# A change to a kernel

A Trainium2 kernel in raw Bass. Each change is traced through the code before it is run; then its result is given, and at the end why.

## The inputs

From the reference program:

~~~python
D_MODEL = 1024
BATCH = 1
SEQ = 512
DEPTH = 2
N_MIXERS = 2
HEAD_DIM = 64
A_Q_HEADS = 12
A_KV_HEADS = 4
A_GROUP = A_Q_HEADS // A_KV_HEADS
WINDOW = 128
BLOCK = 128
SPAN = BLOCK + 2 * WINDOW
B_HEADS = 12
GRID_W = 64
NB_ROWS_MAX = 8
NB_COLS = 16
MEM_HEADS = 4
MEM_LEN = 256
N_BUCKETS = 32
MAX_DISTANCE = 128
D_FF = -(-8 * D_MODEL // (3 * 256)) * 256
RMS_EPS = 1e-6
A_IN = (A_Q_HEADS + 2 * A_KV_HEADS + MEM_HEADS) * HEAD_DIM
B_IN = (3 * B_HEADS + MEM_HEADS) * HEAD_DIM
MIX_WIDTH = (A_Q_HEADS + MEM_HEADS) * HEAD_DIM
NEG = -1e30
DEPTH_2 = 1
CHUNK = 64
RWKV_HEAD_DIM = 64
RWKV_WIDTH = D_MODEL
RWKV_HEADS = RWKV_WIDTH // RWKV_HEAD_DIM
CONV_WIDTH = D_MODEL
CONV_KERNEL = 31
DECAY_LORA = D_MODEL // 16
A_LORA = D_MODEL // 16
V_LORA = D_MODEL // 32
G_LORA = D_MODEL // 8
D_FF_2 = -(-8 * D_MODEL // (3 * 256)) * 256
N_IN_COLS = 3 * RWKV_WIDTH + 2 * CONV_WIDTH + 2 * D_MODEL
LN_EPS = 1e-5
GN_EPS = 64e-5
_drawn_inputs = setup_inputs
def setup_inputs(seed=0):
    out = dict(first_inputs(seed))
    for name, value in second_inputs(seed + 1).items():
        if name != "x":
            out[name + "_2"] = value
    return out
def setup_inputs(seed=0):
    import zlib
    import numpy as np
    out = dict(_drawn_inputs(seed))
    spreads = {}
    factors = {'sink_a': 8.0,
     'post_ffn_norm_2': 3.04,
     'decay_w1_2': 3.373,
     'decay_w2_2': 3.676,
     'gn_w_2': 4.063,
     'gn_b_2': 48.262,
     'conv_b_2': 8.0,
     'conv_ln_b_2': 36.916,
     'conv_ln_w_2': 5.798}
    for name, (base, spread) in spreads.items():
        noise = np.random.default_rng([zlib.crc32(name.encode()), seed]).standard_normal(out[name].shape)
        drawn = base * np.exp(spread * noise) if base else spread * noise
        out[name] = __import__('jax').numpy.asarray(drawn.astype(out[name].dtype))
    for name, factor in factors.items():
        out[name] = (out[name] * factor).astype(out[name].dtype)
    return out
~~~

## The kernel

This version passes the check below. Parts that the changes do not touch are left out, as marked.

~~~python
import numpy as np
import concourse.bass as bass
from concourse import mybir
from contextlib import ExitStack
P = 128
D = 1024
KD = D // P
TOK = 512
NT = TOK // P
HD = 64
HEADS = 12
KV_HEADS = 4
# ... lines 13 to 17 left out
RH = D // HD
C = 64
NC = TOK // C
TAPS = 31
EPS_RMS, EPS_LN, EPS_GN = 1e-6, 1e-5, 64e-5
# ... lines 23 to 25 left out
GRID_R, GRID_C = 8, 64
# ... lines 27 to 37 left out
def constants():
    c = {}
    c["ident"] = np.eye(P, dtype=np.float32)
    e = np.zeros((P, NT, NT), np.float32)
    for j in range(NT):
        e[:, j, j] = 1.0
    c["quarter_sum"] = e
    s = np.zeros((NT, NT, P), np.float32)
# ... lines 46 to 59 stand in the diff
    far = np.maximum(np.abs(n), 1).astype(np.float32)
    large = exact + (np.log(far / np.float32(exact)).astype(np.float32) / np.float32(np.log(128 / exact))
                     * np.float32(half - exact)).astype(np.int32)
    large = np.minimum(large, half - 1)
    bucket = np.where(n < 0, half, 0) + np.where(np.abs(n) < exact, np.abs(n), large)
    hot = np.zeros((32, 512), np.float32)
    hot[bucket, np.arange(512)] = 1.0
# ... lines 67 to 94 left out
M_STRICT, M_INCL, M_UP, M_LOW, M_EYE = 0, 1, 2, 3, 9
class Panel:
    def __init__(self, src, kc, scale=None, split=False):
        self.src, self.kc, self.scale, self.split = src, kc, scale, split
# ... lines 99 to 102 left out
def build(nc, t, out, scratch):
# ... lines 104 to 107 left out
    with ctx:
# ... lines 109 to 112 left out
        sg = Signals()
        base = 16512
        cursor = [base]
        def at(name, shape, offset, dt=f32):
            return nc.alloc_sbuf_tensor_at(name, shape, dt, offset=offset)
        def take(name, shape, dt=f32):
            n = 4 * int(np.prod(shape[1:]))
            o = cursor[0]
            cursor[0] = o + (n + 31) // 32 * 32
            return at(name, shape, o, dt)
# ... lines 123 to 129 stand in the diff
        sinks = take("sinks", [P, HEADS])
        q4 = take("q4", [NT, 3, P])
        spread_off = cursor[0]
        spread_s = take("spread_s", [P, TOK])
        row_max = take("row_max", [P, 4])
        row_sum = take("row_sum", [P, 2, 8])
        decay_end = take("decay_end", [P, KD, NC])
# ... lines 137 to 143 stand in the diff
        x_off = cursor[0]
        x_res = take("x_res", [P, KD, TOK])
        raw = take("raw", [P, 4, 11, P])
        w_hi = [take(f"w_hi{i}", [P, 11, P], f32r) for i in range(2)]
        w_lo = [take(f"w_lo{i}", [P, 11, P], f32r) for i in range(2)]
        h_off = cursor[0]
        h_hi = take("h_hi", [P, KD, TOK], f32r)
# ... lines 151 to 153 left out
        big = cursor[0]
        unit = 16384
# ... lines 156 to 162 left out
        q_wide = at("q_wide", [P, 2, KD, TOK], h_off)
# ... lines 164 to 186 left out
        u_r, u_k, u_v, u_w, u_kk, u_b = (at(f"u_{n}", [P, KD, TOK], big + i * unit)
# ... lines 188 to 195 left out
        wk["bk"] = at("wk_bk", [P, 2, RH, C], x_off)
        wk["tri"] = at("wk_tri", [P, RH, C], x_off + 8192)
        wk["z"] = at("wk_z", [P, RH, C], x_off + 12288)
        wk["uv"] = at("wk_uv", [P, 2, RH, C], big + 3 * unit)
        wk["xx"] = at("wk_xx", [P, RH, C], big + 3 * unit + 8192)
# ... lines 201 to 209 stand in the diff
        end = max(ro, ffo + 8192, so + 12288 + 3072)
        assert end <= nc.sbuf_usable_end, (end, nc.sbuf_usable_end)
        ps = ctx.enter_context(nc.psum_tensor("ps", [P, 8, 512], f32))
        def vec(name, c, i=0):
            v = (V0[name] + i) * KD + c
            return vecs[:, v:v + 1]
# ... lines 216 to 261 left out
        for scaled in (0, 1):
            l.panels.append(Panel((t["decay_w1_2"][0].rearrange("(k p) n -> p k n", p=P),
                                   t["a_1_2"][0].rearrange("(k p) n -> p k n", p=P)), KD,
                                  scale=("wa" if scaled else None), split=True))
# ... lines 266 to 364 left out
        def parts(kind, half, i, bank):
            hs = slice(8 * half, 8 * half + 8)
            src = ps[:, bank, :].rearrange("p (h n) -> p h n", n=C)
# ... lines 368 to 400 left out
            i += cnt
        taps_rows = t["conv_dw_2"][0].rearrange("v (c p) -> (v c) p", p=P)
# ... lines 403 to 409 stand in the diff
        def scale_by_decay(dve, c):
            dve.wait_ge(sg["decay"], 3 * (c + 1))
            d = tmp[2 * (c % 2)]
# ... lines 413 to 421 stand in the diff
            n_rpb = rp.shape[1]
            sp.dma_start(rp, bass.AP(t["rpb"].tensor, t["rpb"].offset, [[0, 16], [1, n_rpb]])
                         ).then_inc(sg["rpb_copied"], 16)
            for p, pan in enumerate(panels):
# ... lines 426 to 440 left out
                if pan.split:
                    sp.dma_start(dst[:, :, 0:64], pan.src[0]).then_inc(loaded[p % 4], 16)
                    sp.dma_start(dst[:, :, 64:128], pan.src[1]).then_inc(loaded[p % 4], 16)
                else:
                    sp.dma_start(dst, pan.src).then_inc(loaded[p % 4], 16)
# ... lines 446 to 450 left out
        def _(pool):
            nxt = [0]
            def split_lo(upto):
                while nxt[0] < min(upto, len(panels)):
# ... lines 455 to 467 left out
                    src, hi, lo = raw[:, p % 4, 0:pan.kc, :], w_hi[p % 2][:, 0:pan.kc, :], w_lo[p % 2][:, 0:pan.kc, :]
                    nc.gpsimd.tensor_tensor(lo, src, hi.bitcast(f32), ALU.subtract).then_inc(lo_done, 1)
# ... lines 470 to 484 left out
            def attention(layer):
# ... lines 486 to 492 left out
                        nc.gpsimd.tensor_copy(score[:, i % 4, w:w + 1], ul[i]["sink"]).then_inc(sg["sink_put"], 1)
# ... lines 494 to 500 stand in the diff
                    freed(pool, g)
# ... lines 502 to 506 left out
            def add_residual(name, src):
# ... lines 508 to 520 left out
            attention(1)
# ... lines 522 to 528 stand in the diff
            for n in ("lora", "conv_in"):
# ... lines 530 to 539 left out
            for c in range(KD):
                split_lo(L["conv_out"].p0 + c + 2)
                if c >= 2:
                    freed(pool, L["conv_out"].g0 + c - 2)
                pool.dma_start(gate_t[c % 2], scratch["z"][KD + c]).then_inc(sg[f"zc_in{c % 2}"], 16)
                if c >= 1:
                    freed(pool, L["conv_out"].g0 + c - 1)
                    pool.dma_start(scratch["conv"][c - 1], z_t[(c - 1) % 2]).then_inc(sg[f"conv_part_out{(c - 1) % 2}"], 16)
            freed(pool, L["conv_out"].g0 + KD - 1)
# ... lines 549 to 564 stand in the diff
                for half in range(2):
                    half_out(pool, "labT", j, half)
                    for cb in range(2):
                        w = wk["lab_eye"][side(cb), half::2, C * cb:C * cb + C]
                        ins = nc.gpsimd.tensor_tensor(w, w, masks[side(cb), M_EYE:M_EYE + 1, :].broadcast_to([64, 8, C]), ALU.add)
                    ins.then_inc(sg["lab_eye"], 1)
                pool.wait_ge(sg["lab_eye"], 2 * j + 2)
                for half in range(2):
                    for cb in range(2):
                        b = (side(cb), slice(8 * half, 8 * half + 8), slice(C * cb, C * cb + C))
                        ins = nc.gpsimd.tensor_tensor(wk["triT"][b], wk["lab_eye"][b],
                                                      masks[side(cb), M_UP:M_UP + 1, :].broadcast_to([64, 8, C]), ALU.mult)
                    ins.then_inc(sg["triT_first"], 1)
# ... lines 578 to 584 stand in the diff
                pool.wait_ge(sg[f"conv_part_out{par}"], 16 * KD // 2)
            for c in range(KD):
                pool.dma_start(u_kk[:, c, :], scratch["z"][c]).then_inc(sg["merge_in"], 16)
                pool.dma_start(u_b[:, c, :], scratch["conv"][c]).then_inc(sg["merge_in"], 16)
# ... lines 589 to 595 left out
        def _(act):
# ... lines 597 to 599 left out
            def link(ins):
                own[0] += 1
                ins.then_inc(sg["act_own"], 1)
                act.wait_ge(sg["act_own"], own[0])
            def split_hi(upto):
                while nxt[0] < min(upto, len(panels)):
# ... lines 606 to 613 left out
                    nc.scalar.activation(w_hi[p % 2][:, 0:pan.kc, :], raw[:, p % 4, 0:pan.kc, :],
                                         ACT.Copy).then_inc(hi_done, 1)
# ... lines 616 to 624 left out
            def copy_out(name, dst, scale=1.0):
                for i, b in groups(name):
                    nc.scalar.activation(dst(i), ps[:, b, 0:dst(i).free_size()], ACT.Copy,
                                         scale=scale).then_inc(bank_free[b], 1)
            def squares(src, dst, ready, count, width=TOK):
                for c in range(KD):
                    act.wait_ge(ready, count + c + 1)
                    nc.scalar.activation(dst[:, c, 0:width], src[:, c, 0:width], ACT.Square).then_inc(sg["sq_ready"], 1)
# ... lines 633 to 637 left out
            def high(version, src, gain=None, width=TOK):
                for c in range(KD):
                    act.wait_ge(sg["t_ready"], n["t"] + c + 1)
                    nc.scalar.activation(h_hi[:, c, 0:width], src[:, c, 0:width], ACT.Copy,
                                         scale=(gain(c) if gain else 1.0)).then_inc(hh, 1)
# ... lines 643 to 658 left out
            def evac_squares(name, dst, sq, permuted=False):
                for i, b in groups(name):
                    src, d, q = ps[:, b, :], dst[:, i, :], sq[:, i, :]
                    if permuted:
                        src = src.rearrange("p (c r) -> p r c", r=GRID_R)
# ... lines 664 to 666 left out
            def ffn(tag):
                for i, b in groups("gu" + tag):
# ... lines 669 to 673 left out
                    else:
                        act.wait_ge(sg["hid_ready"], n["ffn"])
                        nc.scalar.activation(hid_hi[:, f, :], hid[:, f % 2, :], ACT.Copy).then_inc(sg["hid_hi_ready"], 1)
                evac_squares("down" + tag, h_out, h_sq)
                std()
            def attention(layer):
# ... lines 680 to 697 left out
                def output(tile):
                    act.wait_ge(sg["o_t"], 8 * layer + tile + 1)
                    nc.scalar.activation(h_hi[:, tile, :], ps[:, 6 + tile % 2, :], ACT.Copy).then_inc(hh, 1)
# ... lines 701 to 718 left out
                out_of(NU - 2)
# ... lines 720 to 726 stand in the diff
            act.wait_ge(sg["rows_clear"], 1)
            for dst, src in vec_loads:
                act.dma_start(dst, src).then_inc(sg["vec_loaded"], 16)
# ... lines 730 to 743 left out
            for c in range(KD):
                nc.scalar.activation(h_hi[:, c, 0:MEM], mem_t[:, c, :], ACT.Copy,
                                     scale=vec("norm_mem", c, 1)).then_inc(hh, 1)
# ... lines 747 to 761 left out
            for i, b in groups("v1"):
                c0 = i * P
                nc.scalar.activation(vtok[0:64, 0, c0:c0 + P], ps[0:64, b, 0:P], ACT.Copy)
                nc.scalar.activation(vtok[:, 1:4, c0:c0 + P], ps[:, b, P:4 * P], ACT.Copy).then_inc(bank_free[b], 1)
                nc.scalar.activation(vtok[0:64, 4, c0:c0 + P], ps[0:64, 4 + i % 2, 0:P],
                                     ACT.Copy).then_inc(sg["v_extra_free"], 1)
# ... lines 768 to 774 left out
            for i, b in groups("lora"):
                if i % 2:
                    nc.scalar.activation(lora_t[0], ps[:, b, :], ACT.Copy).then_inc(bank_free[b], 1)
                    act.wait_ge(sg["lora_sum"], i // 2 + 1)
                    if i == 1:
                        nc.scalar.activation(lora_wa[0:64, :], lora_t[1][0:64, :], ACT.Tanh)
                        nc.scalar.activation(lora_wa[64:P, :], lora_t[1][64:P, :], ACT.Copy).then_inc(sg["lora_ready"], 1)
                    else:
                        nc.scalar.activation(lora_g[:, :], lora_t[1], ACT.Sigmoid).then_inc(sg["lora_ready"], 1)
            for i, b in groups("conv_in"):
                if i % 2 == 0:
# ... lines 786 to 788 left out
                    nc.scalar.activation(gate_t[c % 2], ps[:, b, :], ACT.Sigmoid).then_inc(bank_free[b], 1)
            for i, b in groups("z"):
                if i >= 2:
                    act.wait_ge(sg[f"z_out{i % 2}"], 16 * (i // 2))
                nc.scalar.activation(z_t[i % 2], ps[:, b, :], ACT.Sigmoid).then_inc(bank_free[b], 1)
            for i, b in groups("rkv"):
                which, c = i // KD, i % KD
                nc.scalar.activation((u_r, u_k, u_v)[which][:, c, :], ps[:, b, :], ACT.Copy,
                                     scale=omu[:, which, c:c + 1]).then_inc(sg["rkv_own_part"], 1)
            squares(u_kk, u_w, sg["conv_centered"], 0)
            std()
            for c in range(KD):
                act.wait_ge(sg["conv_scaled"], c + 1)
                nc.scalar.activation(u_w[:, c, :], u_kk[:, c, :], ACT.Silu, scale=vec("conv_ln_w_2", c),
                                     bias=vec("conv_ln_b_2", c)).then_inc(sg["t_ready"], 1)
            act.wait_ge(used, last_reader[8])
            high(9, u_w)
            for i, b in groups("conv_out"):
                pass
# ... lines 808 to 830 stand in the diff
                nc.scalar.activation(tmp_flat[2 * (c % 2) + 1], u_w[:, c, :], ACT.Exp, scale=DECAY).then_inc(sg["decay"], 1)
                nc.scalar.activation(decay_end[:, c, :], cum[:, :, C - 1], ACT.Exp, scale=-DECAY).then_inc(sg["decay"], 1)
            for par in range(2):
                act.wait_ge(sg[f"bonus_out{par}"], 16 * KD // 2)
            act.wait_ge(sg["x_out"], 16)
            act.wait_ge(sg["cleared"], 2)
            for m, (kind, i) in enumerate(products):
# ... lines 838 to 841 left out
                if kind == "ys":
                    nc.scalar.activation(u_r[:, :, i * C:(i + 1) * C], ps[:, bank, :].rearrange("p (c n) -> p c n", n=C),
                                         ACT.Copy).then_inc(bank_out[bank], 1)
                    continue
# ... lines 846 to 856 stand in the diff
            act.wait_ge(used, last_reader[10])
            high(11, u_kk)
            evac_squares("out2", u_r, u_k)
            std()
            prenorm_late(12, 40, lambda c: vec("pre_ffn_norm_2", c), "gu2")
            ffn("2")
        @block.vector
        def _(dve):
            n = {"sum": 0, "rms": 0, "spread": 0, "hid": 0, "step": 0, "sq": 0, "gate": 0}
            own = [0]
            def link(ins):
                own[0] += 1
                ins.then_inc(sg["dve_own"], 1)
                dve.wait_ge(sg["dve_own"], own[0])
            def rstd(eps=EPS_RMS, q=P):
# ... lines 872 to 874 left out
                nc.vector.tensor_scalar(q4[:, 0, 0:q], ps[0:NT, 4, 0:q], 1.0 / D, eps, ALU.mult,
                                        ALU.add).then_inc(sg["var_ready"], 1)
                dve.wait_ge(sg["std_ready"], n["rms"])
                nc.vector.reciprocal(q4[:, 2, 0:q], q4[:, 1, 0:q]).then_inc(sg["row_ready"], 1)
# ... lines 879 to 881 left out
            def sum_step(sq, c, ready):
# ... lines 883 to 886 left out
                ins = nc.vector.tensor_tensor(sq[:, 0, :], sq[:, 0, :], sq[:, c, :], ALU.add)
                ins.then_inc(sg["sum_step"], 1)
# ... lines 889 to 896 left out
            def low(version, src, gain=None, width=TOK):
                for c in range(KD):
                    dve.wait_ge(hh, KD * version + c + 1)
                    a, hi, lo = src[:, c, 0:width], h_hi[:, c, 0:width].bitcast(f32), h_lo[:, c, 0:width]
                    if gain:
                        nc.vector.scalar_tensor_tensor(lo, a, gain(c), hi, ALU.mult, ALU.subtract).then_inc(hl, 1)
# ... lines 903 to 908 left out
            def residual(post, late=None):
                if post:
                    name, src, sq, gain = post
# ... lines 912 to 934 left out
                        nc.vector.tensor_tensor(o, a, b, ALU.mult).then_inc(sg["t_ready"], 1)
# ... lines 936 to 1068 left out
            def conv(count):
                for _ in range(count):
# ... lines 1071 to 1078 left out
                    else:
                        dve.wait_ge(sg["conv_step"], k - 1)
                        nc.vector.scalar_tensor_tensor(u_kk[:, c, s:TOK], u_w[:, c, 0:TOK - s], tap(TAPS - 1 - s, c),
                                                       u_kk[:, c, s:TOK], ALU.mult, ALU.add).then_inc(sg["conv_step"], 1)
# ... lines 1083 to 1093 left out
            for i in range(3 * KD):
# ... lines 1095 to 1098 left out
                nc.vector.scalar_tensor_tensor(u[:, c, 1:TOK], ps[:, g % 4, 0:TOK - 1], vec("mu_rkv_2", c, which),
                                               u[:, c, 1:TOK], ALU.mult, ALU.add).then_inc(bank_free[g % 4], 1)
# ... lines 1101 to 1110 left out
            nc.vector.tensor_scalar(q4[:, 2, :], ps[0:NT, 4, 0:P], 1.0 / D, None, ALU.mult).then_inc(sg["row_ready"], 1)
# ... lines 1112 to 1118 left out
            for c in range(KD):
                nc.vector.tensor_tensor(u_kk[:, c, :], u_kk[:, c, :], ps[:, 5, :], ALU.mult
                                        ).then_inc(sg["conv_scaled"], 1)
            low(9, u_w)
            for c in range(KD):
                g = L["conv_out"].g0 + c
                dve.wait_ge(used, L["conv_out"].p0 + c + 1)
                dve.wait_ge(sg[f"zc_in{c % 2}"], 16 * (c // 2 + 1))
# ... lines 1127 to 1159 stand in the diff
                                             ).then_inc(sg["cum_ready"], 1)
                if c >= 1:
                    scale_by_decay(dve, c - 1)
            scale_by_decay(dve, KD - 1)
# ... lines 1164 to 1169 stand in the diff
            dve.wait_ge(sg["cleared"], 2)
            def heads(bank, r):
# ... lines 1172 to 1174 left out
            for m, (kind, i) in enumerate(products):
                banks = (2 * (m % 4), 2 * (m % 4) + 1)
                for half in range(2):
                    hs = slice(8 * half, 8 * half + 8)
# ... lines 1179 to 1182 left out
                    if kind in ("labT", "lakT", "mrbT", "mrkT"):
                        for cb in range(2):
# ... lines 1185 to 1191 left out
                            ins = nc.vector.tensor_tensor(dst, heads(bank, r), mask(mk, r), ALU.mult)
                    elif kind in ("tri_first", "z"):
                        mk, dst = (M_LOW, wk["tri"]) if kind == "tri_first" else (M_LOW + i[1], wk["z"])
                        ins = nc.vector.tensor_tensor(dst[:, hs, :], heads(bank, slice(0, P)), mask(mk, slice(0, P)), ALU.mult)
                    elif kind == "x":
# ... lines 1197 to 1199 left out
                        ins = nc.vector.tensor_tensor(wk["xx"][r, hs, :], heads(bank, r), wk["xx"][r, hs, :], ALU.add)
                    elif kind == "ys":
                        for e in range(2):
                            s = state[side(e), :, HD * e:HD * e + HD]
                            link(nc.vector.tensor_tensor(s, s, heads(bank, side(e)), ALU.add))
                            ins = nc.vector.tensor_tensor(s, s, decay_end[side(e), :, i:i + 1].broadcast_to([64, KD, C]),
                                                          ALU.mult)
                    else:
                        for dst, src in parts(kind, 0, i, bank):
# ... lines 1209 to 1236 stand in the diff
                g = L["rwkv_out"].g0 + c
                dve.wait_ge(used, L["rwkv_out"].p0 + c + 1)
                nc.vector.tensor_tensor(u_kk[:, c, :], ps[:, g % 4, :], u_kk[:, c, :], ALU.mult
                                        ).then_inc(bank_free[g % 4], 1)
                freed(dve, g)
                nc.vector.tensor_tensor(u_kk[:, c, :], u_kk[:, c, :], u_b[:, c, :], ALU.add).then_inc(sg["t_ready"], 1)
# ... lines 1243 to 1250 left out
        def _(pe):
# ... lines 1252 to 1326 left out
            def all_freed(name):
                for g in range(L[name].g0 + L[name].groups - 4, L[name].g0 + L[name].groups):
                    freed(pe, g)
# ... lines 1330 to 1445 left out
            token_sums(u_w)
            token_spread("conv_centered", KD)
            token_sums(u_w)
            token_spread("conv_scaled", KD)
            project("conv_out")
# ... lines 1451 to 1496 stand in the diff
                banks = (2 * (m % 4), 2 * (m % 4) + 1)
                for half in range(2):
# ... lines 1499 to 1503 left out
                    if kind in ("v", "b_tok", "k_tok"):
                        src = {"v": u_v, "b_tok": u_b, "k_tok": u_k}[kind]
# ... lines 1506 to 1584 left out
                                                            start=False, stop=(c == KD - 1))
# ... lines 1586 to 1617 stand in the diff
            residual(u_k)
            ffn("2")
            pe.wait_ge(sg["x_new"], 7 * KD)
            all_freed("down2")
# ... lines 1622 to 1658 left out
~~~

## The check

Each version is built for the chip and then run in the instruction-level simulator with its race detector on. The run must end, and the outputs must be finite and agree with the reference within bounds. A version can fail by a data race, a semaphore race, a deadlock, NaN or inf, wrong values, a read of memory that it has not written, or a refusal by the build. The simulator fills memory that was never written with NaN and refuses most reads of bytes that still belong to an earlier tile. The race detector takes semaphore waits and drains, with what follows from them, as order. Queue order serves between TensorE's matmuls and transposes, except in the row-tile case below; on another engine it does not order a compute instruction's write after an earlier compute instruction's read, whatever the distance. It also counts as data races, when nothing orders them, two engines on one PSUM bank and 32-partition quadrant, reads included; two matmuls from different row tiles of one tiling mode into one bank and quadrant; and two Pool instructions in which different Q7 cores both read or both write the same 16 partitions, the cores being counted from each operand's start partition. A wait on an engine's compute instruction covers its earlier compute instructions. Most reads of SBUF or PSUM bytes last written under another tensor's name are refused, padding included.

## Change 1, to the kernel above

~~~diff
--- before.py
+++ after.py
@@ -46,14 +46,8 @@
     for j in range(NT):
         s[j, j, :] = 1.0
     c["quarter_spread"] = s
-    hs = np.zeros((P, KD, RH), np.float32)
-    hb = np.zeros((RH, KD, P), np.float32)
-    for k in range(KD):
-        for e2 in range(2):
-            hs[64 * e2:64 * e2 + 64, k, 2 * k + e2] = 1.0
-            hb[2 * k + e2, k, 64 * e2:64 * e2 + 64] = 1.0
-    c["head_sum"] = hs
-    c["head_spread"] = hb
+    half = np.arange(P) // HD
+    c["head_ones"] = (half[:, None] == half[None, :]).astype(np.float32)
     rel = np.arange(-255, 257)
     n = -rel
     half, exact = 16, 8
@@ -123,7 +117,7 @@
         ident = take("ident", [P, P])
         quarter_sum = take("quarter_sum", [P, NT, NT])
         quarter_spread = take("quarter_spread", [NT, NT, P])
-        head_sum = take("head_sum", [P, KD, RH])
+        head_ones = take("head_ones", [P, P])
         masks = take("masks", [P, 10, C])
         vecs = take("vecs", [P, N_VEC * KD])
         omu = take("omu", [P, 4, KD])
@@ -137,7 +131,8 @@
         o = cursor[0]
         mkT = at("mkT", [P, 2, 2, MEM], o)
         mv = at("mv", [P, 2, 2, MEM], o + 4096)
-        head_spread = at("head_spread", [RH, KD, P], o)
+        o_mem = o
+        a2_wide = at("a2_wide", [P, D], o)
         lora_wa = at("lora_wa", [P, TOK], o + 4096)
         lora_g = at("lora_g", [P, TOK], o + 6144)
         cursor[0] = o + 8192
@@ -201,9 +196,9 @@
         state = at("state", [P, KD, 2 * HD], big + 3 * unit + 12288)
         tmp = [at(f"tmp{i}", [P, NC, C + 1], h_off + 2112 * i) for i in range(10)]
         starts = at("starts", [P, TOK], h_off + 2112 * 10)
-        w2a2 = at("w2a2", [P, D], h_off + 2112 * 10 + 2048)
-        head_row = at("head_row", [RH, 2, TOK], h_off + 2112 * 10 + 2048 + 4096)
-        g2 = at("g2", [P, D], big + 3 * unit)
+        w2_wide = at("w2_wide", [P, D], h_off + 2112 * 10 + 2048)
+        norms = at("norms", [P, 2, TOK], h_off + 2112 * 10 + 2048 + 4096)
+        g2 = at("g2", [P, D], o_mem)
         gate_t = [u_b[:, i, :] for i in range(2)]
         z_t = [u_b[:, 2 + i, :] for i in range(2)]
         lora_t = [u_b[:, 4 + i, :] for i in range(2)]
@@ -403,7 +398,6 @@
         vec_loads.append((vec_rows[:, 2, :], taps_rows[0:P, :]))
         vec_loads.append((vec_rows[0:TAPS * KD - P, 3, :], taps_rows[P:TAPS * KD, :]))
         tmp_flat = [at(f"tmpf{i}", [P, TOK], h_off + 2112 * i)[:, :] for i in range(10)]
-        y_rows = at("y_rows", [RH, 3, TOK], big + 3 * unit + 4096)
         out_s = at("out_s", [P, NT, D], big)
         conv_steps = [(c, s) for c0 in range(0, KD, 2) for s in range(TAPS) for c in (c0, c0 + 1)]
         T_GATE = KD * 5
@@ -413,9 +407,9 @@
             inv = tmp_flat[2 * (c % 2) + 1]
             r, kk = (u[:, c, :].rearrange("p (n t) -> p n t", t=C) for u in (u_r, u_kk))
             nc.vector.tensor_tensor(r, r, d[:, :, 1:C + 1], ALU.mult)
+            dve.wait_ge(sg["b_ready"], c + 1)
             nc.vector.scalar_tensor_tensor(kk, kk, -1.0, d[:, :, 0:C], ALU.mult, ALU.mult)
-            nc.vector.tensor_tensor(u_k[:, c, :], u_k[:, c, :], inv, ALU.mult)
-            nc.vector.tensor_tensor(u_b[:, c, :], u_b[:, c, :], inv, ALU.mult).then_inc(sg["b_tilde"], 1)
+            nc.vector.tensor_tensor(u_k[:, c, :], u_k[:, c, :], inv, ALU.mult).then_inc(sg["k_tilde"], 1)
         @block.sync
         def _(sp):
             rp = scratch["rpb_rows"]
@@ -494,7 +488,7 @@
                 def widen(tile):
                     for e in range(2):
                         b, src = ul[8 * tile + 4 * e]["from"]
-                        ins = nc.gpsimd.tensor_scalar(q_wide[:, e, tile, :], src, head_sum[:, 0, b:b + 1], None, ALU.mult)
+                        ins = nc.gpsimd.tensor_scalar(q_wide[:, e, tile, :], src, head_ones[:, 64 * b:64 * b + 1], None, ALU.mult)
                     ins.then_inc(sg["q_wide_ready"], 1)
                 pool.wait_ge(used, last_reader[2 if layer == 0 else 5])
                 for g in range(L[f"qm{layer}"].g0 + L[f"qm{layer}"].groups - 4, L[f"qm{layer}"].g0 + L[f"qm{layer}"].groups):
@@ -522,7 +516,6 @@
             add_residual("out1", mix_out)
             split_lo(L["gu1"].p1)
             add_residual("down1", h_out)
-            pool.dma_start(head_spread[:, :, :], t["head_spread"]).then_inc(sg["spread_loaded"], 16)
             split_lo(lora.p0 + 2)
             pool.wait_ge(sg["x_new"], 8 * 5)
             pool.dma_start(scratch["x"], x_res[:, :, :]).then_inc(sg["x_out"], 16)
@@ -549,16 +542,25 @@
             pool.dma_start(scratch["conv"][KD - 1], z_t[(KD - 1) % 2]).then_inc(sg[f"conv_part_out{(KD - 1) % 2}"], 16)
             split_lo(L["rwkv_out"].p0 + 2)
             pool.wait_ge(used, L["conv_out"].p1)
-            pool.dma_start(w2a2[0:64, :], t["decay_w2_2"][0]).then_inc(sg["w2a2_loaded"], 16)
-            pool.dma_start(w2a2[64:128, :], t["a_2_2"][0]).then_inc(sg["w2a2_loaded"], 16)
+            pool.dma_start(w2_wide[0:64, :], t["decay_w2_2"][0]).then_inc(sg["w2a2_loaded"], 16)
+            pool.dma_start(a2_wide[64:128, :], t["a_2_2"][0]).then_inc(sg["w2a2_loaded"], 16)
             pool.dma_start(starts[:, :], t["chunk_starts"]).then_inc(sg["w2a2_loaded"], 16)
             for c in range(KD):
+                pool.wait_ge(sg["rk_ready"], c + 1)
+                nc.gpsimd.tensor_tensor(u_b[:, c, :], u_b[:, c, :], u_kk[:, c, :], ALU.mult).then_inc(sg["b_ready"], 1)
                 pool.wait_ge(sg["bonus_v"], c + 1)
                 pool.dma_start(scratch["bonus"][c], tmp_flat[4 + c % 2]).then_inc(sg[f"bonus_out{c % 2}"], 16)
+            pool.wait_ge(sg["b_ready"], KD)
+            for c in range(KD):
+                pool.wait_ge(sg["decay"], 3 * (c + 1))
+                nc.gpsimd.tensor_tensor(u_b[:, c, :], u_b[:, c, :], tmp_flat[2 * (c % 2) + 1], ALU.mult
+                                        ).then_inc(sg["b_tilde"], 1)
             for par in range(2):
                 pool.wait_ge(sg[f"bonus_out{par}"], 16 * KD // 2)
             pool.wait_ge(sg["w_sig"], KD)
             pool.wait_ge(sg["b_tilde"], KD)
+            pool.wait_ge(sg["k_tilde"], KD)
+            pool.dma_start(g2[:, :], t["g_2_2"][0]).then_inc(sg["g2_loaded"], 16)
             nc.gpsimd.memset(wk["lab_eye"][:, :, :], 0.0)
             nc.gpsimd.memset(wk["triT"][:, :, :], 0.0).then_inc(sg["cleared"], 1)
             for j in range(NC // 2):
@@ -578,7 +580,6 @@
             product_out(pool, "ys", NC - 1)
             for c in range(KD):
                 pool.dma_start(u_v[:, c, :], scratch["bonus"][c]).then_inc(sg["bonus_in"], 16)
-            pool.dma_start(g2[:, :], t["g_2_2"][0]).then_inc(sg["g2_loaded"], 16)
             pool.wait_ge(sg["x_out"], 16)
             pool.dma_start(x_res[:, :, :], scratch["x"]).then_inc(sg["x_in_again"], 16)
             for par in range(2):
@@ -720,7 +721,7 @@
                 out_of(NU - 1)
                 output(7)
             for name, dst in (("ident", ident[:, :]), ("quarter_sum", quarter_sum[:, :, :]),
-                              ("quarter_spread", quarter_spread[:, :, :]), ("head_sum", head_sum[:, :, :]),
+                              ("quarter_spread", quarter_spread[:, :, :]), ("head_ones", head_ones[:, :]),
                               ("chunk_masks", masks[:, :, :])):
                 act.dma_start(dst, t[name]).then_inc(sg["const_loaded"], 16)
             act.dma_start(mem_in[:, :, :], t["mem"][0].rearrange("(n p) d -> p n d", p=P)).then_inc(sg["mem_loaded"], 16)
@@ -808,23 +809,31 @@
             act.wait_ge(used, last_reader[9])
             for par in range(2):
                 act.wait_ge(sg[f"conv_part_out{par}"], 16 * KD // 2)
+            act.wait_ge(sg["temps_free"], 1)
+            for c in range(KD + 1):
+                if c < KD:
+                    nc.scalar.activation(u_kk[:, c, :], u_k[:, c, :], ACT.Copy, scale=vec("k_k_2", c))
+                    if c >= 2:
+                        act.wait_ge(sg["kk_sums"], c - 1)
+                    nc.scalar.activation(tmp_flat[1 + 2 * (c % 2)], u_k[:, c, :], ACT.Square, scale=vec("k_k_2", c)
+                                         ).then_inc(sg["kk_sq"], 1)
+                if c >= 1:
+                    act.wait_ge(sg["kk_sums"], c)
+                    if c >= 3:
+                        act.wait_ge(sg["kk_ready"], c - 2)
+                    nc.scalar.activation(norms[:, (c - 1) % 2, :], ps[:, 4 + (c - 1) % 2, :], ACT.Sqrt
+                                         ).then_inc(sg["kk_norm"], 1)
             for c in range(KD):
                 act.wait_ge(sg["pre_a"], c + 1)
                 nc.scalar.activation(u_b[:, c, :], ps[:, 6 + c % 2, :], ACT.Sigmoid,
                                      bias=vec("a_0_2", c)).then_inc(sg["a_ready"], 1)
-                act.wait_ge(sg["kk_scaled"], c + 1)
-                nc.scalar.activation(u_w[:, c, :], u_kk[:, c, :], ACT.Square).then_inc(sg["kk_sq"], 1)
-            act.wait_ge(sg["kk_sums"], 1)
-            nc.scalar.activation(head_row[:, 0, :], ps[0:RH, 4, :], ACT.Sqrt).then_inc(sg["kk_norm"], 1)
-            act.wait_ge(sg["rk_summed"], KD)
-            nc.scalar.activation(head_row[:, 1, :], ps[0:RH, 5, :], ACT.Copy).then_inc(sg["bonus_row"], 1)
-            for c in range(KD):
                 act.wait_ge(sg["pre_w"], c + 1)
-                nc.scalar.activation(u_w[:, c, :], ps[:, 6 + c % 2, :], ACT.Sigmoid,
+                nc.scalar.activation(u_w[:, c, :], ps[:, 2 + c % 2, :], ACT.Sigmoid,
                                      bias=vec("decay_w0_2", c)).then_inc(sg["w_sig"], 1)
             for c in range(KD):
                 act.wait_ge(sg["cum_ready"], c + 1)
                 if c >= 2:
+                    act.wait_ge(sg["k_tilde"], c - 1)
                     act.wait_ge(sg["b_tilde"], c - 1)
                 cum = u_w[:, c, :].rearrange("p (n t) -> p n t", t=C)
                 nc.scalar.activation(tmp[2 * (c % 2)][:, :, 1:C + 1], cum, ACT.Exp, scale=-DECAY).then_inc(sg["decay"], 1)
@@ -846,11 +855,13 @@
                 for dst, src in parts(kind, 1, i, bank):
                     ins = nc.scalar.activation(dst, src, ACT.Copy)
                 ins.then_inc(bank_out[bank], 1)
-            for c in range(KD):
-                act.wait_ge(sg["y_centered"], c + 1)
-                nc.scalar.activation(u_k[:, c, :], u_r[:, c, :], ACT.Square).then_inc(sg["y_sq"], 1)
-            act.wait_ge(sg["y_var"], 1)
-            nc.scalar.activation(y_rows[:, 2, :], y_rows[:, 1, :], ACT.Sqrt).then_inc(sg["y_std"], 1)
+            for c in range(KD + 3):
+                if c < KD:
+                    act.wait_ge(sg["y_centered"], c + 1)
+                    nc.scalar.activation(u_k[:, c, :], u_r[:, c, :], ACT.Square).then_inc(sg["y_sq"], 1)
+                if c >= 3:
+                    act.wait_ge(sg["y_var"], c - 2)
+                    nc.scalar.activation(u_k[:, c - 3, :], u_k[:, c - 3, :], ACT.Sqrt).then_inc(sg["y_std"], 1)
             high(10, u_r)
             for i, b in groups("rwkv_out"):
                 pass
@@ -1127,33 +1138,33 @@
                 if c >= 2:
                     dve.wait_ge(sg[f"conv_part_out{c % 2}"], 16 * (c // 2))
                 nc.vector.tensor_tensor(z_t[c % 2], ps[:, g % 4, :], gate_t[c % 2], ALU.mult).then_inc(bank_free[g % 4], 1)
+            nc.vector.memset(w2_wide[64:128, :], 0.0)
+            nc.vector.memset(a2_wide[0:64, :], 0.0)
             for i in (0, 2):
-                link(nc.vector.memset(tmp[i][:, :, 0:1], 1.0))
-            for c in range(KD):
-                nc.vector.tensor_scalar(u_kk[:, c, :], u_k[:, c, :], vec("k_k_2", c), None, ALU.mult
-                                        ).then_inc(sg["kk_scaled"], 1)
-            dve.wait_ge(sg["kk_norm"], 1)
-            link(nc.vector.tensor_scalar(head_row[:, 0, :], head_row[:, 0, :], 1e-12, None, ALU.max))
-            nc.vector.reciprocal(head_row[:, 0, :], head_row[:, 0, :]).then_inc(sg["kk_inv"], 1)
-            for c in range(KD):
-                dve.wait_ge(sg["kk_spread"], c + 1)
-                nc.vector.tensor_tensor(u_kk[:, c, :], u_kk[:, c, :], ps[:, 6 + c % 2, :], ALU.mult
-                                        ).then_inc(sg["kk_ready"], 1)
-                dve.wait_ge(sg["a_ready"], c + 1)
-                a, b = tmp_flat[6 + c % 2], tmp_flat[8 + c % 2]
-                link(nc.vector.tensor_scalar(a, u_b[:, c, :], vec("k_a_2", c), omu[:, 3, c:c + 1], ALU.mult, ALU.add))
-                link(nc.vector.tensor_tensor(u_k[:, c, :], u_k[:, c, :], a, ALU.mult))
-                nc.vector.tensor_tensor(u_b[:, c, :], u_b[:, c, :], u_kk[:, c, :], ALU.mult)
-                if c >= 2:
-                    dve.wait_ge(sg["rk_summed"], c - 1)
-                nc.vector.scalar_tensor_tensor(b, u_r[:, c, :], vec("r_k_2", c), u_k[:, c, :], ALU.mult, ALU.mult
-                                               ).then_inc(sg["rk_ready"], 1)
-            for c in range(KD):
-                dve.wait_ge(sg["bonus_spread"], c + 1)
-                if c >= 2:
-                    dve.wait_ge(sg[f"bonus_out{c % 2}"], 16 * (c // 2))
-                nc.vector.tensor_tensor(tmp_flat[4 + c % 2], u_v[:, c, :], ps[:, 6 + c % 2, :], ALU.mult
-                                        ).then_inc(sg["bonus_v"], 1)
+                ins = nc.vector.memset(tmp[i][:, :, 0:1], 1.0)
+            ins.then_inc(sg["temps_free"], 1)
+            for c in range(KD):
+                dve.wait_ge(sg["kk_norm"], c + 1)
+                norm = norms[:, c % 2, :]
+                link(nc.vector.tensor_scalar(norm, norm, 1e-12, None, ALU.max))
+                link(nc.vector.reciprocal(norm, norm))
+                nc.vector.tensor_tensor(u_kk[:, c, :], u_kk[:, c, :], norm, ALU.mult).then_inc(sg["kk_ready"], 1)
+            for c in range(KD + 1):
+                if c < KD:
+                    dve.wait_ge(sg["a_ready"], c + 1)
+                    a, b = tmp_flat[6 + c % 2], tmp_flat[8 + c % 2]
+                    link(nc.vector.tensor_scalar(a, u_b[:, c, :], vec("k_a_2", c), omu[:, 3, c:c + 1], ALU.mult, ALU.add))
+                    link(nc.vector.tensor_tensor(u_k[:, c, :], u_k[:, c, :], a, ALU.mult))
+                    if c >= 2:
+                        dve.wait_ge(sg["rk_sums"], c - 1)
+                    nc.vector.scalar_tensor_tensor(b, u_r[:, c, :], vec("r_k_2", c), u_k[:, c, :], ALU.mult, ALU.mult
+                                                   ).then_inc(sg["rk_ready"], 1)
+                if c >= 1:
+                    dve.wait_ge(sg["rk_sums"], c)
+                    if c >= 3:
+                        dve.wait_ge(sg[f"bonus_out{(c - 1) % 2}"], 16 * ((c - 1) // 2))
+                    nc.vector.tensor_tensor(tmp_flat[4 + (c - 1) % 2], u_v[:, c - 1, :], ps[:, (c - 1) % 2, :], ALU.mult
+                                            ).then_inc(sg["bonus_v"], 1)
             for c in range(KD):
                 dve.wait_ge(sg["w_sig"], c + 1)
                 nc.vector.tensor_tensor_scan(u_w[:, c, :], starts[:, :], u_w[:, c, :], 0.0, ALU.mult, ALU.add
@@ -1164,6 +1175,7 @@
             for par in range(2):
                 dve.wait_ge(sg[f"bonus_out{par}"], 16 * KD // 2)
             dve.wait_ge(sg["x_out"], 16)
+            dve.wait_ge(sg["b_tilde"], KD)
             nc.vector.memset(wk["lak"][:, :, :, :], 0.0)
             nc.vector.memset(wk["uv"][:, :, :, :], 0.0)
             nc.vector.memset(state[:, :, :], 0.0).then_inc(sg["cleared"], 1)
@@ -1209,28 +1221,26 @@
                             ins = nc.vector.tensor_copy(dst, src)
                     ins.then_inc(bank_out[bank], 1)
             product_out(dve, "ys", NC - 1)
-            dve.wait_ge(sg["y_sums"], 1)
-            nc.vector.tensor_scalar(y_rows[:, 0, :], ps[0:RH, 4, :], 1.0 / HD, None, ALU.mult).then_inc(sg["y_mean"], 1)
-            for c in range(KD):
-                dve.wait_ge(sg["y_mean_spread"], c + 1)
-                nc.vector.tensor_tensor(u_r[:, c, :], u_r[:, c, :], ps[:, 6 + c % 2, :], ALU.subtract
-                                        ).then_inc(sg["y_centered"], 1)
-            dve.wait_ge(sg["y_sums"], 2)
-            nc.vector.tensor_scalar(y_rows[:, 1, :], ps[0:RH, 4, :], 1.0 / HD, EPS_GN, ALU.mult, ALU.add
-                                    ).then_inc(sg["y_var"], 1)
-            dve.wait_ge(sg["y_std"], 1)
-            nc.vector.reciprocal(y_rows[:, 0, :], y_rows[:, 2, :]).then_inc(sg["y_rstd"], 1)
-            dve.wait_ge(sg["bonus_in"], 16 * KD)
-            for c in range(KD):
-                y = u_r[:, c, :]
-                dve.wait_ge(sg["y_rstd_spread"], c + 1)
-                ins = nc.vector.tensor_tensor(y, y, ps[:, 6 + c % 2, :], ALU.mult)
-                ins.then_inc(sg["y_normed"], 1)
-                dve.wait_ge(sg["y_normed"], c + 1)
-                link(nc.vector.tensor_scalar(y, y, vec("gn_w_2", c), vec("gn_b_2", c), ALU.mult, ALU.add))
-                link(nc.vector.tensor_tensor(y, y, u_v[:, c, :], ALU.add))
-                dve.wait_ge(sg["gate_done"], c + 1)
-                nc.vector.tensor_tensor(y, y, ps[:, 4 + c % 2, :], ALU.mult).then_inc(sg["t_ready"], 1)
+            for c in range(KD + 4):
+                if c < KD:
+                    dve.wait_ge(sg["y_sums"], c + 1)
+                    nc.vector.scalar_tensor_tensor(u_r[:, c, :], ps[:, 4 + c % 2, :], -1.0 / HD, u_r[:, c, :], ALU.mult,
+                                                   ALU.add).then_inc(sg["y_centered"], 1)
+                if 2 <= c < KD + 2:
+                    dve.wait_ge(sg["y_sq_sums"], c - 1)
+                    nc.vector.tensor_scalar(u_k[:, c - 2, :], ps[:, 6 + c % 2, :], 1.0 / HD, EPS_GN, ALU.mult, ALU.add
+                                            ).then_inc(sg["y_var"], 1)
+                if c >= 4:
+                    k = c - 4
+                    y, inv = u_r[:, k, :], u_k[:, k, :]
+                    dve.wait_ge(sg["y_std"], k + 1)
+                    link(nc.vector.reciprocal(inv, inv))
+                    link(nc.vector.scalar_tensor_tensor(y, y, vec("gn_w_2", k), inv, ALU.mult, ALU.mult))
+                    if k == 0:
+                        dve.wait_ge(sg["bonus_in"], 16 * KD)
+                    link(nc.vector.scalar_tensor_tensor(y, u_v[:, k, :], vec("gn_b_2", k), y, ALU.add, ALU.add))
+                    dve.wait_ge(sg["gate_done"], k + 1)
+                    nc.vector.tensor_tensor(y, y, ps[:, k % 4, :], ALU.mult).then_inc(sg["t_ready"], 1)
             low(10, u_r)
             dve.wait_ge(sg["merge_in"], 16 * 2 * KD)
             for c in range(KD):
@@ -1451,46 +1461,33 @@
             pe.wait_ge(sg["w2a2_loaded"], 16 * 3)
             pe.wait_ge(sg["lora_ready"], 2)
             pe.wait_ge(*reader[0])
+            pe.wait_ge(sg["temps_free"], 1)
+            for c in range(KD):
+                pe.wait_ge(sg["kk_sq"], c + 1)
+                if c >= 2:
+                    pe.wait_ge(sg["kk_norm"], c - 1)
+                nc.tensor.matmul(ps[:, 4 + c % 2, :], head_ones[:, :], tmp_flat[1 + 2 * (c % 2)],
+                                 start=True, stop=True).then_inc(sg["kk_sums"], 1)
+            all_freed("conv_out")
             for c in range(KD + 1):
                 if c < KD:
                     if c >= 2:
                         pe.wait_ge(sg["a_ready"], c - 1)
-                    nc.tensor.matmul(ps[:, 6 + c % 2, :], w2a2[64:P, c * P:(c + 1) * P], lora_wa[64:P, :],
+                    nc.tensor.matmul(ps[:, 6 + c % 2, :], a2_wide[:, c * P:(c + 1) * P], lora_wa[:, :],
                                      start=True, stop=True).then_inc(sg["pre_a"], 1)
-                if c >= 1:
-                    pe.wait_ge(sg["kk_sq"], c)
-                    last = nc.tensor.matmul(ps[0:RH, 4, :], head_sum[:, c - 1, :], u_w[:, c - 1, :],
-                                            start=(c == 1), stop=(c == KD))
-            last.then_inc(sg["kk_sums"], 1)
-            pe.wait_ge(sg["spread_loaded"], 16)
-            pe.wait_ge(sg["kk_inv"], 1)
-            for c in range(KD + 1):
-                if c < KD:
                     if c >= 2:
-                        pe.wait_ge(sg["kk_ready"], c - 1)
-                    nc.tensor.matmul(ps[:, 6 + c % 2, :], head_spread[:, c, :], head_row[:, 0, :],
-                                     start=True, stop=True).then_inc(sg["kk_spread"], 1)
+                        pe.wait_ge(sg["w_sig"], c - 1)
+                    nc.tensor.matmul(ps[:, 2 + c % 2, :], w2_wide[:, c * P:(c + 1) * P], lora_wa[:, :],
+                                     start=True, stop=True).then_inc(sg["pre_w"], 1)
                 if c >= 1:
                     pe.wait_ge(sg["rk_ready"], c)
-                    nc.tensor.matmul(ps[0:RH, 5, :], head_sum[:, c - 1, :], tmp_flat[8 + (c - 1) % 2],
-                                     start=(c == 1), stop=(c == KD)).then_inc(sg["rk_summed"], 1)
-            pe.wait_ge(sg["bonus_row"], 1)
-            for c in range(KD):
-                if c < 2:
-                    pe.wait_ge(sg["kk_ready"], KD - 1 + c)
-                else:
-                    pe.wait_ge(sg["bonus_v"], c - 1)
-                nc.tensor.matmul(ps[:, 6 + c % 2, :], head_spread[:, c, :], head_row[:, 1, :],
-                                 start=True, stop=True).then_inc(sg["bonus_spread"], 1)
-            for c in range(KD):
-                if c < 2:
-                    pe.wait_ge(sg["bonus_v"], KD - 1 + c)
-                else:
-                    pe.wait_ge(sg["w_sig"], c - 1)
-                nc.tensor.matmul(ps[:, 6 + c % 2, :], w2a2[0:64, c * P:(c + 1) * P], lora_wa[0:64, :],
-                                 start=True, stop=True).then_inc(sg["pre_w"], 1)
+                    if c >= 3:
+                        pe.wait_ge(sg["bonus_v"], c - 2)
+                    nc.tensor.matmul(ps[:, (c - 1) % 2, :], head_ones[:, :], tmp_flat[8 + (c - 1) % 2],
+                                     start=True, stop=True).then_inc(sg["rk_sums"], 1)
             pe.wait_ge(sg["w_sig"], KD)
             pe.wait_ge(sg["b_tilde"], KD)
+            pe.wait_ge(sg["k_tilde"], KD)
             pe.wait_ge(sg["cleared"], 2)
             all_freed("conv_out")
             for m, (kind, i) in enumerate(products):
@@ -1586,32 +1583,28 @@
                     last.then_inc(sg["product_done"], 1)
             for m in range(len(products) - 4, len(products)):
                 product_out(pe, *products[m])
-            for c in range(KD):
-                last = nc.tensor.matmul(ps[0:RH, 4, :], head_sum[:, c, :], u_r[:, c, :], start=(c == 0), stop=(c == KD - 1))
-            last.then_inc(sg["y_sums"], 1)
-            pe.wait_ge(sg["y_mean"], 1)
-            for c in range(KD):
+            pe.wait_ge(sg["g2_loaded"], 16)
+            def gate(c):
+                nc.tensor.matmul(ps[:, c % 4, :], g2[:, c * P:(c + 1) * P], lora_g[:, :], start=True, stop=True
+                                 ).then_inc(sg["gate_done"], 1)
+            for c in range(KD + 2):
+                if 2 <= c < 6:
+                    gate(c - 2)
+                if c < KD:
+                    if c >= 2:
+                        pe.wait_ge(sg["y_centered"], c - 1)
+                    nc.tensor.matmul(ps[:, 4 + c % 2, :], head_ones[:, :], u_r[:, c, :], start=True, stop=True
+                                     ).then_inc(sg["y_sums"], 1)
                 if c >= 2:
-                    pe.wait_ge(sg["y_centered"], c - 1)
-                nc.tensor.matmul(ps[:, 6 + c % 2, :], head_spread[:, c, :], y_rows[:, 0, :], start=True, stop=True
-                                 ).then_inc(sg["y_mean_spread"], 1)
-            for c in range(KD):
-                pe.wait_ge(sg["y_sq"], c + 1)
-                last = nc.tensor.matmul(ps[0:RH, 4, :], head_sum[:, c, :], u_k[:, c, :], start=(c == 0), stop=(c == KD - 1))
-            last.then_inc(sg["y_sums"], 1)
-            pe.wait_ge(sg["y_rstd"], 1)
-            pe.wait_ge(sg["g2_loaded"], 16)
-            for c in range(KD):
-                if c >= 2:
-                    pe.wait_ge(sg["y_normed"], c - 1)
-                else:
-                    pe.wait_ge(sg["y_centered"], KD - 1 + c)
-                nc.tensor.matmul(ps[:, 6 + c % 2, :], head_spread[:, c, :], y_rows[:, 0, :], start=True, stop=True
-                                 ).then_inc(sg["y_rstd_spread"], 1)
-                if c >= 2:
-                    pe.wait_ge(sg["t_ready"], T_GATE + c - 1)
-                nc.tensor.matmul(ps[:, 4 + c % 2, :], g2[:, c * P:(c + 1) * P], lora_g[:, :], start=True, stop=True
-                                 ).then_inc(sg["gate_done"], 1)
+                    k = c - 2
+                    pe.wait_ge(sg["y_sq"], k + 1)
+                    if k >= 2:
+                        pe.wait_ge(sg["y_var"], k - 1)
+                    nc.tensor.matmul(ps[:, 6 + k % 2, :], head_ones[:, :], u_k[:, k, :], start=True, stop=True
+                                     ).then_inc(sg["y_sq_sums"], 1)
+            for c in range(4, KD):
+                pe.wait_ge(sg["t_ready"], T_GATE + c - 3)
+                gate(c)
             pe.wait_ge(sg["t_ready"], T_GATE + KD)
             project("rwkv_out")
             project("out2")
~~~

### Trace

1. Hunks in order.
 - Constants: `head_sum`, `head_spread` become one `head_ones` [128,128].
 - Tiles: `head_ones` 512 B replaces `head_sum` 8*16*4 = 512 B. `a2_wide` (4096 B) and `g2` both sit at `o_mem`. `w2_wide` and `norms` sit in the h region. `y_rows` goes.
 - `scale_by_decay`: `u_b` leaves DVE, a `b_ready` wait is added, `k_tilde` is new.
 - Pool: widen mask, loads, two `u_b` products, earlier `g2`.
 - ACT: norm loop, sigmoids of a and w interleaved, square/Sqrt pipeline.
 - DVE: memsets, norms, bonus, and the y loop.
 - PE: per-chunk `head_ones` matmuls in banks 0-7, gates in banks 0-3.

2. Space. `norms` starts at h_off + 21120 + 2048 + 4096 = 27264 and ends at 31360. `h_hi` and a `low` half of equal size make 32768, if the unseen `h_lo` follows. The old `head_row` had the same offset and per-partition size, so nothing grows. `a2_wide` covers o to o+4096, `lora_wa` begins at o+4096, `lora_g` at o+6144. The old `head_spread` also took 8*128*4 = 4096 B there until the end of the y phase.

3. Constant meaning. `head_ones[:, 64*b:64*b+1]` is one on partitions 64b to 64b+63, which equals old `head_sum[:,0,b]`. As a stationary operand it is symmetric, so each output row holds its own head's sum: sum and spread in one matmul. Loading still makes five `const_loaded` increments.

4. Are all rows of the wide weights written before PE reads 128 rows? DVE memsets `w2_wide[64:128]` and `a2_wide[0:64]`; Pool DMAs the other halves. PE waits `w2a2_loaded` 48 and `temps_free` 1, the latter on the last `tmp` memset, which covers the earlier DVE memsets. Both halves of `lora_wa` are finite, so zero rows add zero. Old PE reads of the h bytes ended: DVE waited `used` up to conv_out's last panel, and Pool waits `L["conv_out"].p1`.

5. Does ACT write `u_kk` and `tmp_flat[1]` too early? It waits `last_reader[9]`, whose PE reads follow `high(9)`, itself after the Silu reads of `u_kk`; this closes ACT's own write-after-read. `temps_free` covers DVE's `low(9)` reads of `h_hi`, and the rkv writes of `u_k`.

6. Norm loop by hand.
 - c=0: square into tmpf1. c=1: square into tmpf3, wait `kk_sums` 1, Sqrt of bank 4 into `norms` 0.
 - c=2: wait `kk_sums` 1, reuse tmpf1, wait 2, Sqrt of bank 5. PE's third matmul into bank 4 waits `kk_norm` 1.
 - c=3: `kk_ready` 1 frees `norms` slot 0. c=8: `kk_sums` 8, `kk_ready` 6, slot 1, last used by index 5.
 DVE's `kk_norm` wait also covers ACT's uncounted write of `u_kk`, which precedes it; the two in-place operations on `norm` are linked. No cycle.

7. Banks at this start. Banks 4 and 5 were last read by DVE (`conv_scaled`, variance), before `temps_free`. `all_freed("conv_out")` precedes any write to banks 0-3. Banks 6 and 7 were already the first `pre_a` banks, after the kept `reader[0]` wait, whose definition is not printed.

8. Interleaved PE loop. c=0: `pre_a` bank 6, `pre_w` bank 2. c=1: banks 7 and 3, then `rk_ready` 1 and a sum in bank 0. c=3: `a_ready` 2, `w_sig` 2, `rk_ready` 3, `bonus_v` 1, bank 0 again. c=8: only a sum, `rk_ready` 8, `bonus_v` 6. ACT alternates `pre_a`, `pre_w` in the same order. Could DVE block it? DVE trip c needs `a_ready` c+1 and `rk_sums` c; PE supplies the latter after `pre_a`(c), and needs only `rk_ready` c, which DVE has already given. Closed.

9. Bonus buffers. At c=3, index 2 waits `bonus_out0` 16 before rewriting tmpf4. Pool sends index 0 after `rk_ready` 1 and `bonus_v` 1, both earlier. tmpf8/9 are reused after `rk_sums` c-1.

10. `u_b` on Pool. The first product follows `rk_ready` c+1, which covers DVE's read of `u_b` and its write of `u_kk`. DVE overwrites `u_kk` only after `b_ready` c+1. Second product: Pool waits its own `b_ready` 8, then `decay` 3(c+1). Is `inv` replaced beneath one reader? ACT at c=2 waits both `k_tilde` 1 and `b_tilde` 1, one per reading engine. DVE's rewrite of `u_r` after its own read in the bonus operation is ordered through `rk_sums`, on PE after `rk_ready`.

11. Clears. DVE has a new `b_tilde` 8 wait before its memsets. Pool waits `w_sig`, both tildes and both `bonus_out`, which cover `starts`, `norms`, `w2_wide` and the temporaries. `g2` overwrites `a2_wide` after `w_sig` 8, which follows the last `pre_w` and therefore every `pre_a`. Some `wk` addresses are left out, so only the waits are judged.

12. Products may now reuse banks 0-3 and 4-7: PE waits `w_sig` 8 and `cleared` 2, after DVE's bonus reads; ACT's readers of banks 4-7 precede `w_sig`.

13. y pipeline. PE first waits `product_out` for the last four products, which span all eight banks.
 - c=0: sum in bank 4; DVE centres `u_r` by -1/64 times PSUM, one PSUM input.
 - c=2: gate 0 in bank 0, `y_centered` 1, sum in bank 4, `y_sq` 1, square sum in bank 6. DVE reads `ps[:, 6 + c % 2]`, same parity as c-2.
 - c=4: DVE index 0 needs `y_std` 1, from ACT trip 3 with `y_var` 1, given at c=2. `gate_done` 1 exists.
 - c=8: DVE index 4 needs `gate_done` 5. PE trip 9 needs `y_sq` 8 and `y_var` 6, both possible from DVE trip 7 and ACT trip 7; then gate 4 waits `T_GATE + 1`, given at DVE trip 4. No cycle.
 - Last: gate 7 waits `T_GATE + 4`, freeing bank 3; ACT's last Sqrt is index 7 with `y_var` 8.

14. Arithmetic and hazards there. (y*gn_w)/std, then (bonus + gn_b) + y, then the gate: the former formula. Writes to `u_k` by ACT, DVE, ACT, DVE are ordered by `y_sq_sums`, `y_var`, `y_std`. `y_std` also covers ACT's square read before DVE rewrites `u_r`. The `bonus_in` wait stands before the first `u_v` read. `project("rwkv_out")` takes banks 0-3 only after `T_GATE + 8`.

15. Removed waits (`spread_loaded`, `kk_inv`, `y_mean`, and so on) guarded buffers that no longer exist. New engine operands are fp32 in SBUF for Pool; it touches no PSUM.

16. No fault found on the printed lines. The riskiest access is Pool's read of `inv` beside ACT's rewrite, closed by `act.wait_ge(sg["b_tilde"], c - 1)`; next is `g2` over `a2_wide`, closed by the `w_sig` wait. The forecast is a pass, with the left-out `wk` addresses as the remaining doubt.

Verdict before the run: it passes the check (chance of passing: 88 in 100).

### Result

The version passed the check.

## Why change 1 passed

A near version deadlocked:

~~~text
DeadlockException: Deadlock detected!
simulate(): machine quiescent with 27 timeline(s) still parked — deadlock:
  core 0 I-2082: parked on SemWait { wait: SyncWait { sync_type: semaphore, id: 101, ant_name: Some("w_hi_ready"), wait_mode: sem_ge_imm, wait_value: Some(247), wait_reg: None }, receive_overhead_ns: 8 }
  core 0 I-21465: parked on SemWait { wait: SyncWait { sync_type: semaphore, id: 196, ant_name: Some("y_centered"), wait_mode: sem_ge_imm, wait_value: Some(6), wait_reg: None }, receive_overhead_ns: 29 }
[cut]
~~~

From that version to this one (the hunks that bear on the fault; 4 others are left out):

~~~diff
--- before.py
+++ after.py
@@ -1583,5 +1584,11 @@
             for m in range(len(products) - 4, len(products)):
                 product_out(pe, *products[m])
+            pe.wait_ge(sg["g2_loaded"], 16)
+            def gate(c):
+                nc.tensor.matmul(ps[:, c % 4, :], g2[:, c * P:(c + 1) * P], lora_g[:, :], start=True, stop=True
+                                 ).then_inc(sg["gate_done"], 1)
             for c in range(KD + 2):
+                if 2 <= c < 6:
+                    gate(c - 2)
                 if c < KD:
                     if c >= 2:
@@ -1596,10 +1603,7 @@
                     nc.tensor.matmul(ps[:, 6 + k % 2, :], head_ones[:, :], u_k[:, k, :], start=True, stop=True
                                      ).then_inc(sg["y_sq_sums"], 1)
-            pe.wait_ge(sg["g2_loaded"], 16)
-            for c in range(KD):
-                if c >= 4:
-                    pe.wait_ge(sg["t_ready"], T_GATE + c - 3)
-                nc.tensor.matmul(ps[:, c % 4, :], g2[:, c * P:(c + 1) * P], lora_g[:, :], start=True, stop=True
-                                 ).then_inc(sg["gate_done"], 1)
+            for c in range(4, KD):
+                pe.wait_ge(sg["t_ready"], T_GATE + c - 3)
+                gate(c)
             pe.wait_ge(sg["t_ready"], T_GATE + KD)
             project("rwkv_out")
~~~

The place most easily broken is the y pipeline. In DVE trip c, centring comes first, and from c=4 the trip ends with `dve.wait_ge(sg["gate_done"], k + 1)`. DVE therefore needs gate 0 before it can centre chunk 5.

In the near version PE issued every gate after the whole `for c in range(KD + 2)` loop. DVE centred chunks 0 to 4, making `y_centered` 5, and stopped on `gate_done` 1. PE trip 7 waits for `y_centered` 6, and so does ACT trip 5. PE could not leave its loop to issue the gate, so the circle was closed. The message shows `y_centered` parked at `wait_value: Some(6)`. The cut text does not name the engine; likely PE or ACT. The `w_hi_ready` wait is likely a consequence.

Here `if 2 <= c < 6: gate(c - 2)` supplies `gate_done` 1 to 4 inside the loop, gate 0 coming after PE trips 0 and 1, which wait for no `y_centered`. DVE trips 4 to 7 consume these four and finish centring, with `y_centered` 8 and `y_var` 6. PE's last trip needs `y_sq` 8 and `y_var` 6, so it ends and issues gate 4. The rule comes from the code: each engine meets its waits in its own program order.

The trace in hindsight. The forecast was right. Step 13 decided it: it ran gate 0 at PE trip 2, `gate_done` 5 at DVE trip 8 and `y_var` 6 for PE trip 9, all of which recount correctly. It did not say that gates placed after the loop would stop DVE at `y_centered` 5. Step 15 is false in "guarded buffers that no longer exist": of the removed waits, `kk_scaled` ordered `u_kk` and `y_normed` ordered `u_r`, and both buffers remain; the `kk_norm` waits, now one per chunk, and the links order them now. Step 1 is too wide in "`head_ones` matmuls in banks 0-7": banks 2 and 3 take `pre_w` and gates, never a `head_ones` matmul. Step 8 is too narrow in "needs only `rk_ready` c": from c=3 that sum also waits for `bonus_v` c-2, which DVE gave at its trip c-2, so its conclusion stands. Steps 7 and 11 leaned on left-out lines, `reader[0]` and some `wk` addresses. The pass settles those doubts for the simulator only; a chip was not run.

To carry over. When a pipelined loop on one engine waits for results that another engine issues only after its own loop, count how far each loop gets before that wait, and check that the first results are issued before the other engine needs the stalled one's next signal.
